# A change to a kernel

A Trainium2 kernel in Tile for eight cores. Each change is traced through the code before it is run; then its result is given, and at the end why.

## The inputs

From the reference program:

~~~python
D_MODEL = 2048
BATCH = 1
SEQ = 512
DEPTH = 1
EPS = 1e-6
MLA_HEADS = 8
QK_NOPE_DIM = 128
QK_ROPE_DIM = 64
V_HEAD_DIM = 128
QK_HEAD_DIM = QK_NOPE_DIM + QK_ROPE_DIM
Q_LORA_RANK = 512
KV_LORA_RANK = 512
MLA_WIDTH = MLA_HEADS * V_HEAD_DIM
CONV_GROUPS = 8
CONV_GROUP_DIM = 128
CONV_WIDTH = CONV_GROUPS * CONV_GROUP_DIM
MIX_WIDTH = MLA_WIDTH + CONV_WIDTH
CONV_KERNEL = 3
ROPE_THETA = 10000.0
Q_BLOCK = 128
IN_SPLITS = (Q_LORA_RANK, KV_LORA_RANK, QK_ROPE_DIM, CONV_WIDTH, CONV_WIDTH, CONV_WIDTH)
IN_WIDTH = sum(IN_SPLITS)
D_FF = 5632
kernel_name = "hymba_mla_shortconv_convffn_encoder_block"
_first_inputs = setup_float32
_narrow_inputs = setup_float32
~~~

The reference program's inputs, by name, type and shape, before any split over the cores:

~~~text
x: bfloat16 [1, 512, 2048]
attn_norm_g: bfloat16 [1, 2048]
w_in: bfloat16 [1, 2048, 4160]
q_a_norm_g: bfloat16 [1, 512]
kv_a_norm_g: bfloat16 [1, 512]
w_q_b: bfloat16 [1, 512, 1536]
w_kv_b: bfloat16 [1, 512, 2048]
sc_conv_w: bfloat16 [1, 3, 1024]
out_norm_attn_g: bfloat16 [1, 1024]
out_norm_conv_g: bfloat16 [1, 1024]
w_o: bfloat16 [1, 2048, 2048]
ffn_norm_g: bfloat16 [1, 2048]
w_ffn_up: bfloat16 [1, 2048, 11264]
ffn_conv_w: bfloat16 [1, 3, 11264]
ffn_conv_b: bfloat16 [1, 11264]
w_ffn_down: bfloat16 [1, 5632, 2048]
final_norm_g: bfloat16 [2048]
~~~

## The kernel

This version passes the check below. Lines that stand in the diff are not repeated here, as marked.

~~~python
import math
import ml_dtypes
import numpy as np
from concourse import bass, mybir
BF = mybir.dt.bfloat16
F32 = mybir.dt.float32
HF = mybir.dt.float16
ACTF = mybir.ActivationFunctionType
OP = mybir.AluOpType
AX = mybir.AxisListType
PE = mybir.EngineType.PE
SP = mybir.EngineType.SP
EPS = 1e-6
S8 = ("core_a", "core_b", "hbm")
GROUPS = [list(range(8))]
NT = 4
def input_shard_spec():
    return {
        "x": (None, S8, None),
        "w_q_b": (None, None, S8),
        "w_kv_b": (None, None, S8),
        "sc_conv_w": (None, None, S8),
        "out_norm_attn_g": (None, S8),
        "out_norm_conv_g": (None, S8),
        "w_o": (None, None, S8),
        "ffn_norm_g": (None, S8),
        "w_ffn_down": (None, None, S8),
        "final_norm_g": (S8,),
    }
def _tables():
    pos = np.arange(512, dtype=np.float32)
    inv = (1.0 / (10000.0 ** (np.arange(0, 64, 2, dtype=np.float32) / 64))).astype(np.float32)
    ang = pos[None, :] * inv[:, None]
    cos, sin = np.cos(ang), np.sin(ang)
    rope = np.concatenate([cos, cos, -sin, sin], axis=0)
    eye = np.eye(128, dtype=np.float32)
    dup = np.zeros((128, 128), np.float32)
    for k in range(128):
        dup[k, k % 64] = 1.0
        dup[k, k % 64 + 64] = 1.0
    return np.concatenate([eye, dup], axis=1).astype(ml_dtypes.bfloat16), rope.astype(np.float16)
def kernel(tc, ins, outs):
    nc = tc.nc
    out = outs[0]
    V, A, G, T = nc.vector, nc.scalar, nc.gpsimd, nc.tensor
    x = ins["x"]
    w_in = ins["w_in"]
    def dep(later, earlier):
        tc.add_manual_dep(
            later.ins,
            earlier.ins.name,
            mybir.DependencyInfo(mybir.DependencyClass.Sync, mybir.DependencyReason.DATA),
            reason="load order",
        )
    from contextlib import ExitStack
# ... lines 56 to 62 stand in the diff
            return ps.tile(shape, dt, name=name, tag="small", bufs=2)
        tabb = cp.tile([128, 256], BF, name="tabb")
        eye = tabb[:, 0:128]
        dup = tabb[:, 128:256]
        ropet = cp.tile([128, 512], HF, name="ropet")
        rope = ropet[:]
        onesb = cp.tile([128, 128], BF, name="onesb")
# ... lines 70 to 79 stand in the diff
        uv = [cp.tile([128, 16, c], BF, name=f"uv{i}") for i, c in enumerate(UC)]
        wd = cp.tile([128, 5, 8, 256], BF, name="wd")
        wdh = cp.tile([128, 4, 256], BF, name="wdh")
        gfin = cp.tile([128, 256], BF, name="gfin")
        r3 = [cp.tile([128, 8, 516], BF, name=f"r3{h}") for h in range(2)]
        x2 = cp.tile([128, NT, 256], F32, name="x2")
        r2b = cp.tile([128, 512], F32, name="r2b")
        p1 = tc.sbuf_pool(name="p1", bufs=1)
        q1 = p1.__enter__()
        xT = [q1.tile([128, 8, 512], BF, name=f"xT{i}") for i in range(2)]
        rC = q1.tile([128, 8, 66], BF, name="rC")
        xra = q1.tile([64, 8, 256], BF, name="xra")
        xr = q1.tile([128, NT, 256], BF, name="xr")
        xo2 = q1.tile([64, 2048], BF, name="xo2")
        wg = [q1.tile([128, 16, 128], BF, name=f"wg{i}") for i in range(2)]
        wq = q1.tile([128, 4, 256], BF, name="wq")
        wkv = q1.tile([128, 4, 256], BF, name="wkv")
        payx = [q1.tile([128, 512], BF, name=f"payx{i}") for i in range(2)]
        payc = q1.tile([128, 66], BF, name="payc")
        pay1 = q1.tile([128, 512], HF, name="pay1")
        r1 = q1.tile([128, 8, 512], HF, name="r1")
        pays = q1.tile([128, 8], BF, name="pays")
        rs = q1.tile([128, 8, 8], BF, name="rs")
        payk = q1.tile([128, 64], HF, name="payk")
        rk = q1.tile([128, 8, 64], HF, name="rk")
        payy = [q1.tile([128, 260], BF, name=f"payy{h}") for h in range(2)]
        ry = [q1.tile([128, 8, 260], BF, name=f"ry{h}") for h in range(2)]
        payo = [q1.tile([128, 260], BF, name=f"payo{h}") for h in range(2)]
        ro = [q1.tile([128, 8, 260], BF, name=f"ro{h}") for h in range(2)]
        pay3 = [q1.tile([128, 516], BF, name=f"pay3{h}") for h in range(2)]
        rx2 = q1.tile([128, 512], F32, name="rx2")
        rx4 = q1.tile([128, NT], F32, name="rx4")
        gcol = q1.tile([128, 1], F32, name="gcol")
        ropeo = q1.tile([128, 64], F32, name="ropeo")
        roperx = q1.tile([128, 64], F32, name="roperx")
        csq = q1.tile([128, 512], BF, name="csq", tag="csq")
        qa_ = q1
        xo = qa_.tile([128, 1024], BF, name="xo", tag="xo")
        wc = qa_.tile([128, 16, 128], BF, name="wc", tag="wc")
        wkr = qa_.tile([128, 16, 128], BF, name="wkr", tag="wkr")
        sqj = qa_.tile([128, 1024], BF, name="sqj", tag="sqj")
        tab_np, rope_np = _tables()
        tab_d = nc.inline_tensor(tab_np, name="tabs")
        rope_d = nc.inline_tensor(rope_np, name="ropes")
        for h in range(2):
            nc.sync.dma_start(out=xo[64 * h:64 * h + 64, :], in_=x[0, :, h * 1024:(h + 1) * 1024])
        A.dma_start(out=tabb[:], in_=tab_d[:, :])
        A.dma_start(out=garow[:], in_=ins["attn_norm_g"][0].rearrange("(k p) -> k p", p=128))
        spid = nc.sync.partition_id()
        gpid = nc.gpsimd.partition_id()
        def win(off):
            return w_in[0, :, bass.ds(spid * 128 + off, 128)].rearrange("(k p) c -> p k c", p=128)
# ... lines 132 to 142 stand in the diff
        cc = es.enter_context(ExitStack())
        c1 = cc.enter_context(tc.collective(replica_groups=GROUPS, shared_outs=[b[:] for b in shared], sems=13))
        def hilo(dst, src, n):
            V.tensor_copy(dst[:, 0:n], src)
            return V.tensor_tensor(dst[:, n:2 * n], src, dst[:, 0:n], OP.subtract)
        def sumr(dst, rcv, n):
            V.tensor_reduce(dst, rcv.rearrange("p r (s t) -> p t r s", s=2), AX.XY, OP.add)
        def bcast(coll, i, dst, src, pat):
            inc = coll.remote_dma_broadcast_einops(dst[:], src[:], remote_sem=coll.sems[i], repeat=pat)
            coll.wait_inc(coll.sems[i], inc, acquire=[dst[:]])
            return coll.last_trigger
        P2 = "R p f -> S p R f"
        def rsqrt(dst, src):
            G.tensor_tensor(dst, src, mhalf[0:src.shape[0], 0:src.shape[-1]], OP.pow)
        def bc(name, r, dst, pool):
            hl = pool.tile([128, 2 * NT], BF, name=f"hl_{name}")
            hilo(hl[:], r, NT)
            for t in range(NT):
                for s in range(2):
                    T.matmul(dst[:, t * 128:(t + 1) * 128], hl[:, s * NT + t:s * NT + t + 1].to_broadcast([128, 128]), eye,
                             start=(s == 0), stop=(s == 1))
        pg = small("pg", [128, 16], BF)
        T.transpose(pg[:], garow[:], eye[0:16, 0:16])
        V.tensor_copy(ga[:], pg[:])
        for i in range(2):
            pt = acc(f"pt{i}", BF, 512)
            for b in range(4):
                kk = i * 4 + b
                T.transpose(pt[:, b * 128:(b + 1) * 128], xo[:, kk * 128:(kk + 1) * 128], eye)
            V.tensor_tensor(
                payx[i][:].rearrange("p (h b t) -> p b h t", h=2, b=4),
                pt[:].rearrange("p (b h t) -> p b h t", b=4, h=2),
                ga[:].rearrange("p (h b) -> p b h", h=2)[:, i * 4:i * 4 + 4, :].unsqueeze(3).to_broadcast([128, 4, 2, 64]),
                OP.mult,
            )
            bcast(c1, 10 + i, xT[i], payx[i], P2)
        ssx = q1.tile([128, 1], F32, name="ssx")
        A.activation(sqj[:], xo[:], ACTF.Square, accum_out=ssx[:])
        sxh = q1.tile([128, 2], BF, name="sxh")
        hilo(sxh[:], ssx[:], 1)
        pss = small("pss", [128, 1])
        for s in range(2):
            T.matmul(pss[:], dup, sxh[:, s:s + 1], start=(s == 0), stop=(s == 1))
        mse = q1.tile([128, 1], F32, name="mse")
        V.tensor_scalar(mse[:], pss[:], 1.0 / 2048, EPS, OP.mult, OP.add)
        rxo = q1.tile([128, 1], F32, name="rxo")
        rsqrt(rxo[:], mse[:])
        V.tensor_copy(payc[:, 64:65], rxo[:])
        V.tensor_copy(payc[:, 65:66], rxo[:])
        prx = small("prx", [128, 64])
        T.matmul(prx[:], payc[0:64, 64:65].to_broadcast([64, 128]), eye[0:64, 0:64], start=True, stop=True)
        lastx = V.tensor_copy(payc[:, 0:64], prx[:])
        bcast(c1, 0, rC, payc, P2)
        rxb = rC[:, :, 0:64]
        pv = small("pv", [128, 15], BF)
        T.transpose(pv[:], vrow[:], eye[0:15, 0:15])
        V.tensor_copy(vec[:], pv[:])
# ... lines 200 to 205 stand in the diff
            return xT[b // 4][:, :, c0:c0 + 64]
# ... lines 207 to 267 stand in the diff
        A.copy(qn[:], pqn[:])
        pqa = acc("pqa")
# ... lines 270 to 314 stand in the diff
            T.matmul(ss[:], qa[:, c], rk[:].rearrange("p r c -> p (r c)"), start=False, stop=True)
            V.tensor_reduce(mx[:, t:t + 1], ss[:], AX.X, OP.max)
# ... lines 317 to 356 stand in the diff
            hs = slice(h * 256, (h + 1) * 256)
# ... lines 358 to 388 stand in the diff
            nn = sums_ap.shape[2] // 2
            tmp = qb.tile([128, nn], F32, name=f"st_{tag}")
            sumr(tmp[:], sums_ap, nn)
            V.tensor_scalar(tmp[:], tmp[:], 1.0 / n, EPS, OP.mult, OP.add)
            rsqrt(dst, tmp[:])
        xc = qb.tile([128, NT, 256], F32, name="xc")
# ... lines 395 to 435 stand in the diff
                in_=w_dn[0].rearrange("(r q) c -> q r c", q=704)[j * 128:(j + 1) * 128])
        for half in range(2):
            nc.sync.dma_start(
                out=wdh[64 * half:64 * half + 64, :, :],
# ... lines 440 to 453 stand in the diff
        ar = [q2.tile([128, 8, 512], BF, name=f"ar{j}") for j in range(6)]
        r4 = [q2.tile([128, 8, 260], BF, name=f"r4{t}") for t in range(NT)]
        av = [q2.tile([128, 512], BF, name=f"av{j}") for j in range(6)]
        pay4 = [q2.tile([128, 260], BF, name=f"pay4{t}") for t in range(NT)]
        c2 = es.enter_context(tc.collective(
            replica_groups=GROUPS, shared_outs=[b[:] for b in ar + r4], sems=10))
        prs = [q2.tile([128, 514], BF, name=f"prs{i}") for i in range(3)]
        for i in range(3):
# ... lines 462 to 516 stand in the diff
            o = pd[t // 2][:, (t % 2) * 256:(t % 2) * 256 + 256]
            if j < 5:
                T.matmul(o, ar[j][:, r, t * 128:(t + 1) * 128], wd[:, j, r, :], start=first, stop=last,
                         skip_group_check=True)
# ... lines 521 to 530 stand in the diff
            s3 = q2.tile([128, 256], BF, name=f"s3{t}", tag="s3", bufs=2)
            s4 = q2.tile([128, 1], F32, name=f"s4{t}")
            A.activation(s3[:], x3[:], ACTF.Square, accum_out=s4[:])
            V.tensor_tensor(pay4[t][:, 0:256], x3[:], gfin[:], OP.mult)
            hilo(pay4[t][:, 256:258], s4[:], 1)
            V.memset(pay4[t][:, 258:260], 0.0)
            bcast(c2, 6 + t, r4[t], pay4[t], P2)
            st = q2.tile([128, 1], F32, name=f"fs{t}")
            sumr(st[:], r4[t][:, :, 256:258], 1)
            V.tensor_scalar(st[:], st[:], 1.0 / 2048, EPS, OP.mult, OP.add)
            rf = q2.tile([128, 1], F32, name=f"rf{t}")
            G.tensor_tensor(rf[:], st[:], mhalf[:, 0:1], OP.pow)
            ot = q2.tile([128, 8, 256], BF, name=f"ot{t}", tag="ot", bufs=2)
            V.tensor_scalar(ot[:], r4[t][:, :, 0:256], rf[:], None, OP.mult)
            nc.sync.dma_start(out=out[0, t * 128:(t + 1) * 128, :], in_=ot[:].rearrange("p r c -> p (r c)"))
~~~

## The check

Each version is built for the chip and then run in the instruction-level simulator with its race detector on. The run must end, and the outputs must be finite and agree with the reference within bounds. A version can fail by a data race, a semaphore race, a deadlock, NaN or inf, wrong values, a read of memory that it has not written, or a refusal by the build. The simulator fills memory that was never written with NaN and refuses most reads of bytes that still belong to an earlier tile. Tile gives a tile its slot at its first write; tiles of one tag take their slots in the order in which the code first writes them, while other ready work may be reordered; a deadlock over slots is found when the kernel is built.

## Change 1, to the kernel above

~~~diff
--- before.py
+++ after.py
@@ -56,7 +56,7 @@
     with ExitStack() as es:
         cp = es.enter_context(tc.sbuf_pool(name="cp", bufs=1))
         ps = es.enter_context(tc.psum_pool(name="ps", bufs=1))
-        es.enter_context(tc.manual_schedule(engines={PE, SP}))
+        es.enter_context(tc.manual_schedule(engines={PE, SP, mybir.EngineType.Activation, mybir.EngineType.DVE, mybir.EngineType.Pool}))
         def acc(name, dt=F32, n=512):
             return ps.tile([128, n], dt, name=name, tag="acc", bufs=6)
         def small(name, shape, dt=F32):
@@ -70,10 +70,12 @@
         mhalf = cp.tile([128, 8], F32, name="mhalf")
         garow = cp.tile([16, 128], BF, name="garow")
         vrow = cp.tile([15, 128], BF, name="vrow")
-        urow = cp.tile([44, 128], BF, name="urow")
+        urow = cp.tile([8, 640], BF, name="urow")
+        mrow = cp.tile([4, 128], BF, name="mrow")
         ga = cp.tile([128, 16], F32, name="ga")
         vec = cp.tile([128, 15], F32, name="vec")
         uvec = cp.tile([128, 44], F32, name="uvec")
+        um = uvec[:, 40:44]
         wo = cp.tile([128, 16, 256], BF, name="wo")
         UC = (256, 448)
         ug = [cp.tile([128, 16, c], BF, name=f"ug{i}") for i, c in enumerate(UC)]
@@ -132,11 +134,19 @@
         nc.sync.dma_start(out=wc[:], in_=win(0))
         A.dma_start(out=vrow[0:4, :], in_=ins["q_a_norm_g"][0].rearrange("(k p) -> k p", p=128))
         A.dma_start(out=vrow[4:8, :], in_=ins["kv_a_norm_g"][0].rearrange("(k p) -> k p", p=128))
-        A.dma_start(out=ropet[:], in_=rope_d[:, :])
-        A.dma_start(out=vrow[8:9, :], in_=ins["out_norm_attn_g"][:, :])
-        A.dma_start(out=vrow[9:10, :], in_=ins["out_norm_conv_g"][:, :])
-        A.dma_start(out=vrow[10:12, :], in_=ins["ffn_norm_g"][0].rearrange("(k p) -> k p", p=128))
-        A.dma_start(out=vrow[12:15, :], in_=ins["sc_conv_w"][0])
+        nc.sync.dma_start(out=ropet[:], in_=rope_d[:, :])
+        nc.sync.dma_start(out=vrow[8:9, :], in_=ins["out_norm_attn_g"][:, :])
+        nc.sync.dma_start(out=vrow[9:10, :], in_=ins["out_norm_conv_g"][:, :])
+        nc.sync.dma_start(out=vrow[10:12, :], in_=ins["ffn_norm_g"][0].rearrange("(k p) -> k p", p=128))
+        nc.sync.dma_start(out=vrow[12:15, :], in_=ins["sc_conv_w"][0])
+        cw = ins["ffn_conv_w"][0].rearrange("t (h c) -> t h c", h=2)
+        cb = ins["ffn_conv_b"][0].rearrange("(h c) -> h c", h=2)
+        for tap in range(4):
+            src = cw[tap] if tap < 3 else cb
+            nc.sync.dma_start(out=urow[2 * tap:2 * tap + 2, :], in_=src[:, bass.ds(spid * 704, 640)])
+        for h in range(2):
+            nc.sync.dma_start(out=mrow[0:3, 64 * h:64 * h + 64], in_=cw[:, h, bass.ds(spid * 704 + 640, 64)])
+            nc.sync.dma_start(out=mrow[3:4, 64 * h:64 * h + 64], in_=cb[h:h + 1, bass.ds(spid * 704 + 640, 64)])
         V.memset(onesb[:], 1.0)
         V.memset(mhalf[:], -0.5)
         shared = [xT[0], xT[1], rC, r1, rs, rk, ry[0], ry[1], ro[0], ro[1], r3[0], r3[1], xra]
@@ -200,6 +210,10 @@
         goa, goc, gf = vec[:, 8:9], vec[:, 9:10], vec[:, 10:12]
         scw = vec[:, 12:15]
         G.tensor_copy(gcol[:], vec[:, bass.ds(gpid, 1)])
+        pw = small("pw", [128, 256])
+        for i in range(18):
+            T.matmul(pw[:], eye, tabb[:], start=True, stop=True, skip_group_check=True)
+        V.tensor_copy(mse[:], pw[:, 0:1])
         def xk(k):
             h, b = divmod(k, 8)
             c0 = (h * 4 + b % 4) * 64
@@ -207,61 +221,85 @@
         KORD = [0, 1, 2, 3, 8, 9, 10, 11, 4, 5, 6, 7, 12, 13, 14, 15]
         d = nc.sync.dma_start(out=wkv[:], in_=ins["w_kv_b"][0].rearrange("(k p) c -> p k c", p=128))
         dep(d, lastx)
-        nc.sync.dma_start(out=wq[:, :, 0:192], in_=ins["w_q_b"][0].rearrange("(k p) c -> p k c", p=128))
+        nc.sync.dma_start(out=wkr[:, :, 0:64], in_=w_in[0, :, 1024:1088].rearrange("(k p) c -> p k c", p=128))
+        for hh in range(2):
+            V.tensor_copy(rx4[64 * hh:64 * hh + 64, :], rC[64 * hh:64 * hh + 64, hh:8:2, 64])
         pc = acc("pc")
         for n, k in enumerate(KORD):
             T.matmul(pc[:], wc[:, k, :], xk(k), start=(n == 0), stop=(n == 15))
         pc3 = pc[:].rearrange("p (r t) -> p r t", r=8)
-        lastc = V.scalar_tensor_tensor(pay1[:].rearrange("p (r t) -> p r t", r=8), pc3, gcol[:], rxb, OP.mult, OP.mult)
+        A.activation(csq[:], pc[:], ACTF.Square)
+        V.scalar_tensor_tensor(pay1[:].rearrange("p (r t) -> p r t", r=8), pc3, gcol[:], rxb, OP.mult, OP.mult)
         bcast(c1, 1, r1, pay1, P2)
-        A.activation(csq[:], pc[:], ACTF.Square)
-        for hh in range(2):
-            V.tensor_copy(rx4[64 * hh:64 * hh + 64, :], rC[64 * hh:64 * hh + 64, hh:8:2, 64])
         pcs = small("pcs", [128, NT])
         for t in range(NT):
             T.matmul(pcs[:, t:t + 1], csq[:, t * 128:(t + 1) * 128], onesb[:, 0:1], start=True, stop=True)
         scs = q1.tile([128, NT], F32, name="scs")
         V.tensor_tensor(scs[:], pcs[:], rx4[:], OP.mult)
         V.tensor_tensor(scs[:], scs[:], rx4[:], OP.mult)
-        hilo(pays[:], scs[:], NT)
+        lasts = hilo(pays[:], scs[:], NT)
         bcast(c1, 2, rs, pays, P2)
-        d = nc.sync.dma_start(out=wkr[:, :, 0:64], in_=w_in[0, :, 1024:1088].rearrange("(k p) c -> p k c", p=128))
-        dep(d, lastc)
-        nc.sync.dma_start(out=wg[0][:], in_=win(1088 + 1024))
+        d = nc.sync.dma_start(out=wq[:, :, 0:192], in_=ins["w_q_b"][0].rearrange("(k p) c -> p k c", p=128))
+        dep(d, lasts)
+        G.tensor_copy(ropeo[:], ropet[:, bass.ds(gpid * 64, 64)])
+        V.tensor_tensor(roperx[:], ropeo[:], payc[:, 0:64], OP.mult)
+        V.tensor_copy(wkr[:, :, 64:96], wkr[:, :, 32:64])
+        V.tensor_copy(wkr[:, :, 96:128], wkr[:, :, 0:32])
+        pk = small("pk", [128, 64])
+        for k in range(16):
+            h, b = divmod(k, 8)
+            c0 = (h * 4 + b % 4) * 64
+            T.matmul(pk[:], wkr[:, k, :], payx[b // 4][:, c0:c0 + 64], start=(k == 0), stop=(k == 15))
+        kro = q1.tile([128, 64], HF, name="kro")
+        V.tensor_tensor(kro[:], pk[:], roperx[:], OP.mult)
+        pk2 = small("pk2", [128, 64])
+        T.matmul(pk2[:], dup, kro[:], start=True, stop=True)
+        lastk = V.tensor_copy(payk[:], pk2[:])
+        bcast(c1, 3, rk, payk, P2)
+        G.tensor_tensor(rx2[:].rearrange("p (r t) -> p r t", r=8), rxb, rxb, OP.mult)
+        d = nc.sync.dma_start(out=wg[0][:], in_=win(1088 + 1024))
+        dep(d, lastk)
         nc.sync.dma_start(out=wg[1][:], in_=win(1088 + 2048))
         wg.append(q1.tile([128, 16, 128], BF, name="wg2", tag="wc"))
         nc.sync.dma_start(out=wg[2][:], in_=win(1088))
         nc.sync.dma_start(out=xo2[:], in_=x[0, :, :])
-        G.tensor_copy(wq[:, :, 192:224], wq[:, :, 160:192])
-        G.tensor_copy(wq[:, :, 224:256], wq[:, :, 128:160])
-        G.tensor_copy(wkr[:, :, 64:96], wkr[:, :, 32:64])
-        G.tensor_copy(wkr[:, :, 96:128], wkr[:, :, 0:32])
-        G.tensor_copy(ropeo[:], ropet[:, bass.ds(gpid * 64, 64)])
-        V.tensor_tensor(roperx[:], ropeo[:], payc[:, 0:64], OP.mult)
         pz = {}
-        def conv_mm(i):
-            pz[i] = acc(f"pz{i}")
-            for n, k in enumerate(KORD):
+        def conv_mm(i, n0=0, n1=16):
+            if i not in pz:
+                pz[i] = acc(f"pz{i}")
+            for n in range(n0, n1):
+                k = KORD[n]
                 T.matmul(pz[i][:], wg[i][:, k, :], xk(k), start=(n == 0), stop=(n == 15))
-        def pz3(i):
-            return pz[i][:].rearrange("p (r t) -> p r t", r=8)
         qb = q1
         qn = qb.tile([128, 512], HF, name="qn")
         qa = qb.tile([128, 512], HF, name="qa")
         kn = qb.tile([128, 512], HF, name="kn")
         vv = qb.tile([128, NT, 128], BF, name="vv")
+        ssq = qb.tile([128, 2, NT], F32, name="ssq")
+        ssq8 = ssq[:].rearrange("p a b -> p (a b)")
+        rqk = qb.tile([128, 2, NT], F32, name="rqk")
+        rqs = qb.tile([128, NT], F32, name="rqs")
+        rkv = rqk[:, 1, :]
         pkn = acc("pkn")
         for k in range(4):
             T.matmul(pkn[:], wkv[:, k, 0:128], r1[:, 4 + k, :], start=(k == 0), stop=(k == 3))
-        ssq = qb.tile([128, 2, NT], F32, name="ssq")
         for i in range(2):
             sumr(ssq[:, i, :], rs[:, 4 * i:4 * i + 4, :], NT)
-        ssq8 = ssq[:].rearrange("p a b -> p (a b)")
         V.tensor_scalar(ssq8, ssq8, 1.0 / 512, EPS, OP.mult, OP.add)
-        rqk = qb.tile([128, 2, NT], F32, name="rqk")
         rsqrt(rqk[:].rearrange("p a b -> p (a b)"), ssq8)
-        rqs = qb.tile([128, NT], F32, name="rqs")
-        rkv = rqk[:, 1, :]
+        pvv = acc("pvv")
+        for t in range(NT):
+            for k in range(4):
+                T.matmul(pvv[:, t * 128:(t + 1) * 128], r1[:, 4 + k, t * 128:(t + 1) * 128], wkv[:, k, 128:256],
+                         start=(k == 0), stop=(k == 3))
+        prkv = acc("prkv")
+        bc("rkv", rkv, prkv, qb)
+        V.tensor_scalar(rqs[:], rqk[:, 0, :], 1.0 / math.sqrt(192.0), None, OP.mult)
+        rkvb = qb.tile([128, 512], F32, name="rkvb", tag="rkvb")
+        A.copy(rkvb[:], prkv[:])
+        V.tensor_copy(wq[:, :, 192:224], wq[:, :, 160:192])
+        V.tensor_copy(wq[:, :, 224:256], wq[:, :, 128:160])
+        V.tensor_tensor(kn[:], pkn[:], rkvb[:], OP.mult)
         pqn = acc("pqn")
         for k in range(4):
             T.matmul(pqn[:], wq[:, k, 0:128], r1[:, k, :], start=(k == 0), stop=(k == 3))
@@ -270,45 +308,22 @@
         for k in range(4):
             T.matmul(pqa[:], wq[:, k, 128:256], r1[:, k, :], start=(k == 0), stop=(k == 3))
         V.tensor_tensor(qa[:], pqa[:], rope, OP.mult)
-        prkv = acc("prkv")
-        bc("rkv", rkv, prkv, qb)
-        rkvb = qb.tile([128, 512], F32, name="rkvb", tag="rkvb")
-        A.copy(rkvb[:], prkv[:])
-        V.tensor_tensor(kn[:], pkn[:], rkvb[:], OP.mult)
-        V.tensor_scalar(rqs[:], rqk[:, 0, :], 1.0 / math.sqrt(192.0), None, OP.mult)
-        pvv = acc("pvv")
-        for t in range(NT):
-            for k in range(4):
-                T.matmul(pvv[:, t * 128:(t + 1) * 128], r1[:, 4 + k, t * 128:(t + 1) * 128], wkv[:, k, 128:256],
-                         start=(k == 0), stop=(k == 3))
         for t in range(NT):
             A.activation(vv[:, t, :], pvv[:, t * 128:(t + 1) * 128], ACTF.Copy, scale=rkv[:, t:t + 1])
-        pk = small("pk", [128, 64])
-        for k in range(16):
-            h, b = divmod(k, 8)
-            c0 = (h * 4 + b % 4) * 64
-            T.matmul(pk[:], wkr[:, k, :], payx[b // 4][:, c0:c0 + 64], start=(k == 0), stop=(k == 15))
-        kro = qa_.tile([128, 64], HF, name="kro")
-        V.tensor_tensor(kro[:], pk[:], roperx[:], OP.mult)
-        pk2 = small("pk2", [128, 64])
-        T.matmul(pk2[:], dup, kro[:], start=True, stop=True)
-        V.tensor_copy(payk[:], pk2[:])
-        bcast(c1, 3, rk, payk, P2)
-        G.tensor_tensor(rx2[:].rearrange("p (r t) -> p r t", r=8), rxb, rxb, OP.mult)
         inc = c1.remote_dma_broadcast_einops(xra[:], xo2[:], remote_sem=c1.sems[12], rearrange="R p (S c) -> S p R c")
         c1.wait_inc(c1.sems[12], inc, acquire=[xra[:]])
-        for hh in range(2):
-            G.tensor_copy(xr[64 * hh:64 * hh + 64, :, :], xra[:, hh:8:2, :])
-        conv_mm(0)
-        zs0 = qb.tile([128, 512], F32, name="zs0", tag="rkvb")
-        V.tensor_tensor(zs0[:], pz[0][:], rx2[:], OP.mult)
+        w_up = ins["w_ffn_up"]
+        def wup(base, c0, n):
+            return w_up[0, :, bass.ds(spid * 704 + base + c0, n)].rearrange("(k p) c -> p k c", p=128)
+        nc.sync.dma_start(out=wo[:], in_=ins["w_o"][0].rearrange("(k p) c -> p k c", p=128))
+        nc.sync.dma_start(out=ug[0][:], in_=wup(0, 0, 256))
         mx = qb.tile([128, NT], F32, name="mx")
         nb = qb.tile([128, NT], F32, name="nb")
         sm = qb.tile([128, NT], F32, name="sm")
         ri = qb.tile([128, NT], F32, name="ri")
         pr = [qb.tile([128, 512], BF, name=f"pr{t}") for t in range(NT)]
         pT = qb.tile([128, NT, 512], BF, name="pT", tag="wkr")
-        for t in range(NT):
+        def soft_a(t):
             ss = acc(f"ss{t}")
             c = slice(t * 128, (t + 1) * 128)
             T.matmul(ss[:], qn[:, c], kn[:], start=True, stop=False)
@@ -317,40 +332,68 @@
             V.scalar_tensor_tensor(nb[:, t:t + 1], mx[:, t:t + 1], -1.0, rqs[:, t:t + 1], OP.mult, OP.mult)
             A.activation(pr[t][:], ss[:], ACTF.Exp, bias=nb[:, t:t + 1], scale=rqs[:, t:t + 1],
                          accum_out=sm[:, t:t + 1])
+        def soft_b(t):
             V.reciprocal(ri[:, t:t + 1], sm[:, t:t + 1])
             V.tensor_scalar(pr[t][:], pr[t][:], ri[:, t:t + 1], None, OP.mult)
+        soft_a(0)
+        soft_a(1)
+        soft_b(0)
+        soft_a(2)
+        soft_b(1)
+        soft_a(3)
+        soft_b(2)
+        soft_b(3)
+        zs0 = qb.tile([128, 512], F32, name="zs0", tag="rkvb")
+        tp = qb.tile([128, 514], BF, name="tp")
+        cu = qb.tile([128, 512], F32, name="cu")
+        osq = qb.tile([128, 512], BF, name="osq")
+        conv_mm(0)
+        V.tensor_tensor(zs0[:], pz[0][:], rx2[:], OP.mult)
         conv_mm(1)
-        tp = qb.tile([128, 514], BF, name="tp")
         V.memset(tp[:, 0:1], 0.0)
         V.memset(tp[:, 513:514], 0.0)
-        cu = qb.tile([128, 512], F32, name="cu")
         V.tensor_tensor(tp[:, 1:513], pz[1][:], zs0[:], OP.mult)
-        A.activation(cu[:], tp[:, 1:513], ACTF.Copy, scale=scw[:, 1:2])
-        V.scalar_tensor_tensor(cu[:], tp[:, 0:512], scw[:, 0:1], cu[:], OP.mult, OP.add)
-        V.scalar_tensor_tensor(cu[:], tp[:, 2:514], scw[:, 2:3], cu[:], OP.mult, OP.add)
-        G.tensor_tensor(cu[:].rearrange("p (r t) -> p r t", r=8), cu[:].rearrange("p (r t) -> p r t", r=8), rxb, OP.mult)
-        osq = qb.tile([128, 512], BF, name="osq")
-        def pv_half(h):
-            for t in (2 * h, 2 * h + 1):
-                pp = acc("pp", BF, 512)
-                for k in range(NT):
-                    T.transpose(pp[:, k * 128:(k + 1) * 128], pr[t][:, k * 128:(k + 1) * 128], eye)
-                A.copy(pT[:, :, t * 128:(t + 1) * 128], pp[:].rearrange("p (k c) -> p k c", k=NT))
+        def pv_t(t):
+            pp = acc("pp", BF, 512)
+            for k in range(NT):
+                T.transpose(pp[:, k * 128:(k + 1) * 128], pr[t][:, k * 128:(k + 1) * 128], eye)
+            A.copy(pT[:, :, t * 128:(t + 1) * 128], pp[:].rearrange("p (k c) -> p k c", k=NT))
+        def pv_a(h):
             po = acc("po", F32, 256)
             hs = slice(h * 256, (h + 1) * 256)
             for k in range(NT):
                 T.matmul(po[:], vv[:, k, :], pT[:, k, hs], start=(k == 0), stop=(k == NT - 1))
             A.activation(osq[:, hs], po[:], ACTF.Square)
             V.tensor_scalar(payo[h][:, 0:256], po[:], goa, None, OP.mult)
+        def pv_b(h):
             pos = small("pos", [128, 2])
             for j in range(2):
                 t = 2 * h + j
                 T.matmul(pos[:, j:j + 1], osq[:, t * 128:(t + 1) * 128], onesb[:, 0:1], start=True, stop=True)
-            hilo(payo[h][:, 256:260], pos[:], 2)
+            last = hilo(payo[h][:, 256:260], pos[:], 2)
             bcast(c1, 4 + h, ro[h], payo[h], P2)
-        pv_half(0)
-        conv_mm(2)
-        pv_half(1)
+            return last
+        pv_t(0)
+        pv_t(1)
+        conv_mm(2, 0, 4)
+        pv_a(0)
+        A.activation(cu[:], tp[:, 1:513], ACTF.Copy, scale=scw[:, 1:2])
+        pv_t(2)
+        pv_t(3)
+        conv_mm(2, 4, 8)
+        lasto = pv_b(0)
+        d = nc.sync.dma_start(out=uv[0][:], in_=wup(5632, 0, 256))
+        dep(d, lasto)
+        V.scalar_tensor_tensor(cu[:], tp[:, 0:512], scw[:, 0:1], cu[:], OP.mult, OP.add)
+        V.scalar_tensor_tensor(cu[:], tp[:, 2:514], scw[:, 2:3], cu[:], OP.mult, OP.add)
+        cu3 = cu[:].rearrange("p (r t) -> p r t", r=8)
+        G.tensor_tensor(cu3, cu3, rxb, OP.mult)
+        pv_a(1)
+        conv_mm(2, 8, 12)
+        pv_b(1)
+        conv_mm(2, 12, 16)
+        for hh in range(2):
+            G.tensor_copy(xr[64 * hh:64 * hh + 64, :, :], xra[:, hh:8:2, :])
         yv = qb.tile([128, 512], BF, name="yv", tag="csq")
         ysq = qb.tile([128, 512], BF, name="ysq")
         for h in range(2):
@@ -358,31 +401,14 @@
             V.tensor_tensor(yv[:, hs], pz[2][:, hs], cu[:, hs], OP.mult)
             A.activation(ysq[:, hs], yv[:, hs], ACTF.Square)
             V.tensor_scalar(payy[h][:, 0:256], yv[:, hs], goc, None, OP.mult)
+        def y_b(h):
             pys = small("pys", [128, 2])
             for j in range(2):
                 t = 2 * h + j
                 T.matmul(pys[:, j:j + 1], ysq[:, t * 128:(t + 1) * 128], onesb[:, 0:1], start=True, stop=True)
-            lasty = hilo(payy[h][:, 256:260], pys[:], 2)
+            last = hilo(payy[h][:, 256:260], pys[:], 2)
             bcast(c1, 6 + h, ry[h], payy[h], P2)
-        nc.sync.dma_start(out=wo[:], in_=ins["w_o"][0].rearrange("(k p) c -> p k c", p=128))
-        w_up = ins["w_ffn_up"]
-        def wup(base, c0, n):
-            return w_up[0, :, bass.ds(spid * 704 + base + c0, n)].rearrange("(k p) c -> p k c", p=128)
-        nc.sync.dma_start(out=ug[0][:], in_=wup(0, 0, 256))
-        d = nc.sync.dma_start(out=uv[0][:], in_=wup(5632, 0, 256))
-        dep(d, lasty)
-        for kind, (name, nrow) in enumerate((("ffn_conv_w", 3), ("ffn_conv_b", 1))):
-            src = ins[name][0] if nrow == 3 else ins[name][:, :]
-            for half in range(2):
-                for tap in range(nrow):
-                    r0 = (3 * kind + tap) * 11 + 5 * half
-                    nc.sync.dma_start(
-                        out=urow[r0:r0 + 5, :],
-                        in_=src[tap, bass.ds(spid * 704 + 5632 * half, 640)].rearrange("(j c) -> j c", c=128))
-                    r1_ = (3 * kind + tap) * 11 + 10
-                    nc.sync.dma_start(
-                        out=urow[r1_:r1_ + 1, 64 * half:64 * half + 64],
-                        in_=src[tap:tap + 1, bass.ds(spid * 704 + 5632 * half + 640, 64)])
+            return last
         ra = qb.tile([128, NT], F32, name="ra")
         rc = qb.tile([128, NT], F32, name="rc")
         def stat(dst, sums_ap, n, tag):
@@ -395,41 +421,69 @@
         x2h = qb.tile([128, NT, 256], BF, name="x2h", tag="sqj")
         ss2 = qb.tile([128, NT], F32, name="ss2")
         sj2 = qb.tile([128, 256], BF, name="sj2")
-        for h in range(2):
-            h2 = slice(2 * h, 2 * h + 2)
-            stat(ra[:, h2], ro[h][:, :, 256:260], 1024, f"ra{h}")
-            pat = acc(f"pat{h}")
-            for j in range(2):
-                t = 2 * h + j
-                o = pat[:, j * 256:(j + 1) * 256]
-                for k in range(8):
-                    T.matmul(o, ro[h][:, k, j * 128:(j + 1) * 128], wo[:, k, :], start=(k == 0), stop=(k == 7))
-                V.scalar_tensor_tensor(xc[:, t, :], o, ra[:, t:t + 1], xr[:, t, :], OP.mult, OP.add)
-            stat(rc[:, h2], ry[h][:, :, 256:260], 1024, f"rc{h}")
-            pcv = acc(f"pcv{h}")
-            for j in range(2):
-                t = 2 * h + j
-                o = pcv[:, j * 256:(j + 1) * 256]
-                for k in range(8):
-                    T.matmul(o, ry[h][:, k, j * 128:(j + 1) * 128], wo[:, 8 + k, :], start=(k == 0), stop=(k == 7))
-                V.scalar_tensor_tensor(x2h[:, t, :], o, rc[:, t:t + 1], xc[:, t, :], OP.mult, OP.add)
-                A.activation(sj2[:], x2h[:, t, :], ACTF.Square, accum_out=ss2[:, t:t + 1])
-            p2 = acc("p2", BF, 512)
+        pat, pcv = {}, {}
+        def attn_stat(h):
+            stat(ra[:, 2 * h:2 * h + 2], ro[h][:, :, 256:260], 1024, f"ra{h}")
+        def conv_stat(h):
+            stat(rc[:, 2 * h:2 * h + 2], ry[h][:, :, 256:260], 1024, f"rc{h}")
+        def attn_wo(t):
+            h, j = divmod(t, 2)
+            if j == 0:
+                pat[h] = acc(f"pat{h}")
+            o = pat[h][:, j * 256:(j + 1) * 256]
+            for k in range(8):
+                T.matmul(o, ro[h][:, k, j * 128:(j + 1) * 128], wo[:, k, :], start=(k == 0), stop=(k == 7))
+            V.scalar_tensor_tensor(xc[:, t, :], o, ra[:, t:t + 1], xr[:, t, :], OP.mult, OP.add)
+        def conv_wo(t):
+            h, j = divmod(t, 2)
+            if j == 0:
+                pcv[h] = acc(f"pcv{h}")
+            o = pcv[h][:, j * 256:(j + 1) * 256]
+            for k in range(8):
+                T.matmul(o, ry[h][:, k, j * 128:(j + 1) * 128], wo[:, 8 + k, :], start=(k == 0), stop=(k == 7))
+            V.scalar_tensor_tensor(x2h[:, t, :], o, rc[:, t:t + 1], xc[:, t, :], OP.mult, OP.add)
+            A.activation(sj2[:], x2h[:, t, :], ACTF.Square, accum_out=ss2[:, t:t + 1])
+        p2 = {}
+        def x2_tr(t):
+            h, j = divmod(t, 2)
+            if j == 0:
+                p2[h] = acc(f"p2{h}", BF, 512)
             for f in range(2):
-                for j in range(2):
-                    t = 2 * h + j
-                    T.transpose(p2[:, f * 256 + j * 128:f * 256 + j * 128 + 128], x2h[:, t, f * 128:(f + 1) * 128], eye)
-            for f in range(2):
-                A.activation(pay3[h][:, f * 256:(f + 1) * 256], p2[:, f * 256:(f + 1) * 256], ACTF.Copy, scale=gf[:, f:f + 1])
-            last3 = hilo(pay3[h][:, 512:516], ss2[:, 2 * h:2 * h + 2], 2)
+                T.transpose(p2[h][:, f * 256 + j * 128:f * 256 + j * 128 + 128], x2h[:, t, f * 128:(f + 1) * 128], eye)
+        def x2_send(h):
+            A.activation(pay3[h][:, 0:256], p2[h][:, 0:256], ACTF.Copy, scale=gf[:, 0:1])
+            V.tensor_scalar(pay3[h][:, 256:512], p2[h][:, 256:512], gf[:, 1:2], None, OP.mult)
+            last = hilo(pay3[h][:, 512:516], ss2[:, 2 * h:2 * h + 2], 2)
             bcast(c1, 8 + h, r3[h], pay3[h], P2)
             for j in range(2):
                 t = 2 * h + j
-                V.scalar_tensor_tensor(x2[:, t, :], pcv[:, j * 256:(j + 1) * 256], rc[:, t:t + 1], xc[:, t, :], OP.mult, OP.add)
+                V.scalar_tensor_tensor(x2[:, t, :], pcv[h][:, j * 256:(j + 1) * 256], rc[:, t:t + 1], xc[:, t, :], OP.mult, OP.add)
+            return last
+        attn_stat(0)
+        y_b(0)
+        lasty = y_b(1)
+        d = nc.sync.dma_start(out=ug[1][:], in_=wup(0, 256, 448))
+        dep(d, lasty)
+        attn_wo(0)
+        attn_wo(1)
+        attn_stat(1)
+        attn_wo(2)
+        conv_stat(0)
+        conv_wo(0)
+        conv_wo(1)
+        x2_tr(0)
+        conv_stat(1)
+        attn_wo(3)
+        x2_tr(1)
+        x2_send(0)
+        conv_wo(2)
+        conv_wo(3)
+        x2_tr(2)
+        x2_tr(3)
+        last3 = x2_send(1)
         w_dn = ins["w_ffn_down"]
-        d = nc.sync.dma_start(out=ug[1][:], in_=wup(0, 256, 448))
+        d = nc.sync.dma_start(out=uv[1][:], in_=wup(5632, 256, 448))
         dep(d, last3)
-        nc.sync.dma_start(out=uv[1][:], in_=wup(5632, 256, 448))
         for j in range(5):
             nc.sync.dma_start(
                 out=wd[:, j, :, :],
@@ -440,14 +494,28 @@
                 in_=w_dn[0].rearrange("(m h q) c -> h q m c", h=2, q=704)[half, 640:704])
         nc.sync.dma_start(out=gfin[:], in_=ins["final_norm_g"][:].unsqueeze(0).to_broadcast([128, 256]))
         pu = small("pu", [128, 44], BF)
-        T.transpose(pu[:], urow[:], eye[0:44, 0:44])
+        for j in range(5):
+            T.transpose(pu[:, 8 * j:8 * j + 8], urow[:, j * 128:(j + 1) * 128], eye[0:8, 0:8])
+        T.transpose(pu[:, 40:44], mrow[:], eye[0:4, 0:4])
         V.tensor_copy(uvec[:], pu[:])
-        r2 = qb.tile([128, NT], F32, name="r2")
-        for h in range(2):
-            stat(r2[:, 2 * h:2 * h + 2], r3[h][:, :, 512:516], 2048, f"r2{h}")
+        r2 = cp.tile([128, NT], F32, name="r2")
+        r2hl = cp.tile([128, 8], BF, name="r2hl")
         pr2 = acc("pr2")
-        bc("r2", r2[:], pr2, cp)
-        A.copy(r2b[:], pr2[:])
+        def r2_stat(h):
+            h2 = slice(2 * h, 2 * h + 2)
+            tmp = cp.tile([128, 2], F32, name=f"st_r2{h}")
+            sumr(tmp[:], r3[h][:, :, 512:516], 2)
+            V.tensor_scalar(tmp[:], tmp[:], 1.0 / 2048, EPS, OP.mult, OP.add)
+            rsqrt(r2[:, h2], tmp[:])
+            hilo(r2hl[:, 4 * h:4 * h + 4], r2[:, h2], 2)
+        def r2_bc(h):
+            for j in range(2):
+                t = 2 * h + j
+                for s in range(2):
+                    c = 4 * h + 2 * s + j
+                    T.matmul(pr2[:, t * 128:(t + 1) * 128], r2hl[:, c:c + 1].to_broadcast([128, 128]), eye,
+                             start=(s == 0), stop=(s == 1))
+            A.copy(r2b[:, h * 256:(h + 1) * 256], pr2[:, h * 256:(h + 1) * 256])
         cc.close()
         p1.__exit__(None, None, None)
         q2 = es.enter_context(tc.sbuf_pool(name="p2", bufs=1, reuse_waits="tile"))
@@ -462,55 +530,77 @@
             V.memset(prs[i][:, 0:1], 0.0)
             V.memset(prs[i][:, 513:514], 0.0)
         cnt = [0]
-        def up_mm(j, gate):
-            pu_ = acc(f"pu{j}{int(gate)}")
+        def up_mm(j, gate, halves=(0, 1)):
+            if (j, gate) not in pus:
+                pus[(j, gate)] = acc(f"pu{j}{int(gate)}")
+            pu_ = pus[(j, gate)]
             if j < 5:
                 w = (ug if gate else uv)[0 if j < 2 else 1]
                 c0 = (j if j < 2 else j - 2) * 128
-                parts = [(0, 128, w, c0, 128)]
             else:
-                parts = [(0, 64, ug[1], 384, 64), (64, 128, uv[1], 384, 64)]
-            for h in range(2):
+                w, c0 = wmix, 0
+            for h in halves:
                 for k in range(16):
-                    if j < 5:
-                        T.matmul(pu_[:, h * 256:(h + 1) * 256], w[:, k, c0:c0 + 128], r3[h][:, k // 2, (k % 2) * 256:(k % 2) * 256 + 256],
-                                 start=(k == 0), stop=(k == 15))
-                    else:
-                        T.matmul(pu_[:, h * 256:(h + 1) * 256], wmix[:, k, :], r3[h][:, k // 2, (k % 2) * 256:(k % 2) * 256 + 256],
-                                 start=(k == 0), stop=(k == 15))
+                    T.matmul(pu_[:, h * 256:(h + 1) * 256], w[:, k, c0:c0 + 128], r3[h][:, k // 2, (k % 2) * 256:(k % 2) * 256 + 256],
+                             start=(k == 0), stop=(k == 15))
             return pu_
+        pus = {}
         wmix = q2.tile([128, 16, 128], BF, name="wmix")
-        G.tensor_copy(wmix[:, :, 0:64], ug[1][:, :, 384:448])
-        G.tensor_copy(wmix[:, :, 64:128], uv[1][:, :, 384:448])
-        def up_ew(pu_, vidx, name):
+        def up_ew(pu_, w0, w1, w2, bb, name):
             p = prs[cnt[0] % 3]
             cnt[0] += 1
             u = q2.tile([128, 512], F32, name=f"u_{name}", tag="u", bufs=4)
             V.tensor_tensor(p[:, 1:513], pu_[:], r2b[:], OP.mult)
-            A.activation(u[:], p[:, 1:513], ACTF.Identity, scale=uvec[:, 11 + vidx:12 + vidx],
-                         bias=uvec[:, 33 + vidx:34 + vidx])
-            V.scalar_tensor_tensor(u[:], p[:, 0:512], uvec[:, vidx:vidx + 1], u[:], OP.mult, OP.add)
-            V.scalar_tensor_tensor(u[:], p[:, 2:514], uvec[:, 22 + vidx:23 + vidx], u[:], OP.mult, OP.add)
+            A.activation(u[:], p[:, 1:513], ACTF.Identity, scale=w1, bias=bb)
+            V.scalar_tensor_tensor(u[:], p[:, 0:512], w0, u[:], OP.mult, OP.add)
+            V.scalar_tensor_tensor(u[:], p[:, 2:514], w2, u[:], OP.mult, OP.add)
             return u
         def silu(dst, src):
             A.activation(dst, src, ACTF.Silu)
         sg = {}
-        for js in ((0, 1), (2, 3), (4,)):
-            for j in js:
-                u = up_ew(up_mm(j, True), j, f"g{j}")
-                s = q2.tile([128, 512], BF, name=f"sg{j}", tag="sg", bufs=3)
-                silu(s[:], u[:])
-                sg[j] = s
-            for j in js:
-                u = up_ew(up_mm(j, False), 5 + j, f"v{j}")
-                V.tensor_tensor(av[j][:], u[:], sg[j][:], OP.mult)
-                bcast(c2, j, ar[j], av[j], P2)
-        u = up_ew(up_mm(5, True), 10, "m")
+        def taps(j, half):
+            return [uvec[:, 8 * j + 2 * q + half:8 * j + 2 * q + half + 1] for q in range(4)]
+        def gate_ew(j):
+            u = up_ew(pus[(j, True)], *taps(j, 0), f"g{j}")
+            s = q2.tile([128, 512], BF, name=f"sg{j}", tag="sg", bufs=3)
+            silu(s[:], u[:])
+            sg[j] = s
+        def val_ew(j):
+            u = up_ew(pus[(j, False)], *taps(j, 1), f"v{j}")
+            V.tensor_tensor(av[j][:], u[:], sg[j][:], OP.mult)
+            bcast(c2, j, ar[j], av[j], P2)
+        r2_stat(0)
+        up_mm(0, True, (0,))
+        up_mm(1, True, (0,))
+        r2_bc(0)
+        r2_stat(1)
+        up_mm(0, True, (1,))
+        r2_bc(1)
+        gate_ew(0)
+        up_mm(1, True, (1,))
+        gate_ew(1)
+        for j in (0, 1):
+            up_mm(j, False)
+            val_ew(j)
+        G.tensor_copy(wmix[:, :, 0:64], ug[1][:, :, 384:448])
+        G.tensor_copy(wmix[:, :, 64:128], uv[1][:, :, 384:448])
+        for j in (2, 3):
+            up_mm(j, True)
+            gate_ew(j)
+        for j in (2, 3):
+            up_mm(j, False)
+            val_ew(j)
+        up_mm(5, True)
+        u = up_ew(pus[(5, True)], um[:, 0:1], um[:, 1:2], um[:, 2:3], um[:, 3:4], "m")
         s = q2.tile([128, 512], BF, name="sg5", tag="sg", bufs=3)
         silu(s[64:128, :], u[0:64, :])
         V.tensor_tensor(av[5][64:128, :], u[64:128, :], s[64:128, :], OP.mult)
         inc = c2.remote_dma_broadcast_einops(ar[5][64:128], av[5][64:128], remote_sem=c2.sems[5], repeat=P2)
         c2.wait_inc(c2.sems[5], inc, acquire=[ar[5][64:128]])
+        up_mm(4, True)
+        gate_ew(4)
+        up_mm(4, False)
+        val_ew(4)
         G.tensor_copy(ar[5][0:64, 1:8:2, :], ar[5][64:128, 0:8:2, :])
         pd = [acc(f"pd{h}") for h in range(2)]
         def dn(t, j, r, first, last):
@@ -521,10 +611,17 @@
             else:
                 T.matmul(o, ar[5][:, 2 * r + 1, t * 128:(t + 1) * 128], wdh[:, r, :], start=first, stop=last,
                          skip_group_check=True)
+        started = set()
+        def dn_j(t, j, last=False):
+            for r in range(8 if j < 5 else 4):
+                dn(t, j, r, t not in started, last and r == (7 if j < 5 else 3))
+                started.add(t)
+        for j in (0, 1):
+            for t in range(NT):
+                dn_j(t, j)
         for t in range(NT):
-            for j in range(6):
-                for r in range(8 if j < 5 else 4):
-                    dn(t, j, r, j == 0 and r == 0, j == 5 and r == 3)
+            for j in (2, 3, 5, 4):
+                dn_j(t, j, j == 4)
             o = pd[t // 2][:, (t % 2) * 256:(t % 2) * 256 + 256]
             x3 = q2.tile([128, 256], F32, name=f"x3{t}", tag="x3", bufs=2)
             V.tensor_tensor(x3[:], o, x2[:, t, :], OP.add)
~~~

### Trace

1. Hunks in order.
- `manual_schedule` now lists all five compute queues.
- `urow` goes from [44,128] to [8,640]. `mrow` [4,128] and the view `um` are new.
- `ropet` and some `vrow` loads move to SP, and the `urow`/`mrow` loads move early.
- 18 dummy matmuls fill `pw` (tag "small").
- The `wkr`/`pk`/`payk` block, the `wq` load, `pvv` and `prkv` move. Softmax is split into `soft_a`/`soft_b`, and `conv_mm` takes ranges.
- pv, y, wo and x2 are cut into pieces. `r2`, `r2hl` and the `st_r2` tiles go to `cp`.
- `up_mm` takes halves and `wmix` is filled later. j=5 now precedes j=4.
- The down projection runs j 0,1 over all t, then per t the order 2,3,5,4.

2. Does in-order issue on every queue deadlock over "acc" (6 slots)? First writes run pt0, pt1, pc, pkn, pvv, prkv. Then pqn takes pt0's slot and pqa takes pt1's, both read by the payx multiplies.
- ss0 takes pc's slot, read by csq and pay1. ss1 takes prkv's, read by `rkvb`. ss2 and ss3 take pkn's and pqn's, read by kn and qn.
- pz0 and pz1 take pqa's and pvv's, read by qa and by the four `vv` copies printed before the softmax. The two pp tiles follow ss0 and ss1, pz2 follows ss2, po follows ss3, and the next two pp tiles follow pz0 and pz1.
- Later: the second po, then pat0, pat1, pcv0, p20, pcv1, p21, then pu0T, pu1T, pr2, pu0F and so on to pd0, pd1. In each case the previous tenant's last reader is printed before the new first write, so no queue waits for something behind itself.

3. "small" (2 slots): pg, pss, prx, pv, pw, pcs, pk, pk2, pos, pos, pys, pys, pu. pw is read by `V.tensor_copy(mse[:], pw[:, 0:1])` before pk, and pcs is read by `scs` before pk2. `mse` was already consumed by `rsqrt(rxo[:], mse[:])`, so overwriting it is a tracked write-after-read. Nothing is left open.

4. SBUF tags: pT (tag "wkr") is first written after the pk matmuls read wkr. zs0 (tag "rkvb") comes after kn. yv follows csq, and wg2 follows wc. sg (3 slots) goes sg0, sg1, sg2, then sg3 on sg0's slot after `val_ew(0)`, then sg5 and sg4. All old reads are printed earlier.

5. Are the new SP gates circular? wq waits on `lasts`, which needs csq, pcs and rx4. wg[0] waits on `lastk`, which needs wkr, payx, ropet and payc. uv[0] waits on `lasto`, which needs wg[2], queued before it. ug[1] waits on `lasty`, and uv[1] on `last3`; the latter needs wo, loaded before. No gate waits on a load queued behind it.

6. Are the tap indices right? `urow` row 2·tap+h, block j, transposes to `pu[:, 8j+2·tap+h]`, since each transpose writes 8 columns at 8j. `taps(j, half)` returns 8j+2q+half for q=0..3: w0, w1, w2, bias. j=4 ends at column 39. `mrow` gives columns 40..43, read as um 0..3 with bias last. Rows hold gate in 0:64 and value in 64:128, matching `wmix`. The transposes write even bf16 counts on 4-byte boundaries. This is consistent.

7. Are reads preceded by writes? `up_mm(5, True)` follows both `G.tensor_copy(wmix...)` lines. `pus` is defined before the first call. `r2hl` column 4h+2s+j is written by `hilo(r2hl[:, 4h:4h+4])` with hi then lo, so the index fits. `gate_ew(0)` reads all of r2b after `r2_bc(1)`. `dn` with j=5 reads ar[5] partitions 0:64, filled by the G copy before it.

8. Space near the limit, in bytes per partition. With 32-byte padding, cp is 4192 (tables, vectors, urow 1280, mrow 256) + wo 8192 + ug/uv 45056 + wd 20480 + wdh 2048 + gfin 512 + r3 16512 + x2 4096 + r2b 2048 + 128 = 103264. p1 comes to 110336, with tags shared. The sum is 213600 against about 208 KiB; the older text gives 212320. Without padding the new sum is about 212870, close to the limit. The usable size is stated only approximately, so this stays a real but undecided risk of refusal.

9. Split accumulation groups: is a partial sum ever disturbed? `conv_mm(2, 0, 4)` to `(2, 12, 16)` has pz2 in its own bank with one start at n=0, and nothing else writes that bank. `up_mm` half 0 runs k=0..15 to completion before half 1 starts, even where other banks come between. `r2_bc` finishes s=0,1 for each t before the next t. These survive.

10. Now the down projection. `pd = [acc(f"pd{h}") for h in range(2)]`: t=0 uses columns 0:256 of pd0 and t=1 columns 256:512, so both groups share one 2 KiB bank and all four quadrants. The start flag is `t not in started`, hence per t, not per bank. By hand:
- j=0,t=0: r=0 start, r=1..7 add. Columns 0:256 hold the j=0 sum and their bits are set.
- j=0,t=1: r=0 has start=True. The Trainium skill's PSUM page says a first matmul with the clearing flag resets the written-bits over the whole bank for the quadrants written, data untouched. So the bits of columns 0:256 are cleared.
- j=0,t=2 and t=3: the same in pd1, and t=3 clears t=2's bits.
- j=1,t=0,r=0: start=False, bits clear, so it overwrites. The eight j=0 products of t=0 are gone; r=1..7 then add.
- j=1,t=1: its own bits were set after its start, so it adds correctly.
- The last loop adds j=2,3,5,4 for each t, with nothing starting again.

11. Does anything close this? In the old loop t=0 ran through j=5,r=3 before t=1's start, so each group was complete when its neighbour's start came. The new loop leaves t=0 and t=2 open across that start. `skip_group_check=True` silences a check and changes no flag. The same PSUM page warns that two open groups in one bank may not both use the clearing flag, and that no error is raised. Queue order on TensorE makes this happen identically on every run.

12. Size of the error: x3 for t=0 and t=2, that is tokens 0..127 and 256..383, lacks the j=0 term, which is 1024 of 5632 hidden channels. The values stay finite and pass through the final norm. Half the rows lose about 18% of the feed-forward channels, which a bounded comparison should see unless that branch is small beside the residual.

13. Weighing. Slots, gates and indices hold on the printed lines. The space sum could refuse the build first, but hangs on padding and an approximate limit. The lost j=0 sums are certain under the stated PSUM rule. The forecast is finite but wrong output, with refusal for space second.

Verdict before the run: it gives wrong values (chance of passing: 23 in 100).

### Result

The version was refused by the build.

~~~text
ValueError: Not enough space for pool "p1" with 107.75 kb per partition, max_allocated=0 in MemoryType.SB. There was 107 kb per partition left
Pool allocated at kernel.py:107
~~~

## Trying a fix

Step 8's open risk is the fault: its 110336 bytes are the message's 107.75 kb for p1, and cp, enlarged by `urow` and `mrow`, leaves 107. At least 0.75 kb must go; `cu` can reuse dead `xo`'s 2048-byte slot. The lost sums of steps 10 and 11 are mended too.

~~~diff
--- before.py
+++ after.py
@@ -346,5 +346,5 @@
         zs0 = qb.tile([128, 512], F32, name="zs0", tag="rkvb")
         tp = qb.tile([128, 514], BF, name="tp")
-        cu = qb.tile([128, 512], F32, name="cu")
+        cu = qb.tile([128, 512], F32, name="cu", tag="xo")
         osq = qb.tile([128, 512], BF, name="osq")
         conv_mm(0)
@@ -615,6 +615,6 @@
         def dn_j(t, j, last=False):
             for r in range(8 if j < 5 else 4):
-                dn(t, j, r, t not in started, last and r == (7 if j < 5 else 3))
-                started.add(t)
+                dn(t, j, r, t // 2 not in started, last and r == (7 if j < 5 else 3))
+                started.add(t // 2)
         for j in (0, 1):
             for t in range(NT):
~~~

Pool p1 shrinks by 2 kb to 105.75 kb, below 107, and p2 needs about 101.8 kb. The last reads of `xo` are printed long before `cu` is first written, so no slot cycle arises. One start per pd bank clears all its bits; the first product of t=1 or t=3 then overwrites and later ones add. A hidden ordering fault in the five manual queues remains the main risk, smaller than the two mended faults. Chance of passing: 80 in 100.

The patched version passed the check.

The run confirms that the patched version builds, so both pools fit, and that its outputs agree; it was not run on a chip. The try's "at least 0.75 kb" came from the message: 107.75 kb for p1 against the 107 kb left. The patch cures the space fault and gives up nothing of the change: `cu` only reuses bytes that `xo` no longer needs. `ysq`, 1024 bytes, could have taken that slot instead. The start flag per bank rests on the PSUM rule; no run tested that hunk alone.

## Why change 1 failed

The deciding rule is that padded tiles of `cp` and `p1` together must fit in the SBUF space of a partition. The Trainium skill's SBUF page gives about 208 KiB usable, and the refusal agrees. Before the change the two pools took 101888 and 110432 bytes, 212320 in all, so about 500 bytes of slack protected these lines.

On a chip. The build refuses this version, so no program exists and nothing reaches a chip.

The trace in hindsight. Step 8 reached the right figures: 103264, 110336 and 213600 against about 208 KiB. It then set an unpadded sum of "about 212870" beside them and called the risk "real but undecided". Tile pads each SBUF tile to 32 bytes per partition, so the unpadded total was never available.

The same padded count puts the passing kernel inside the limit, so count and limit were consistent with a known pass. A growth of 1280 bytes against about 500 bytes of slack settles it from the printed tile shapes.

Step 13 then ranked the lost sums of step 10 above a refusal that stops the build first. Step 10's tracing of two open groups in one bank agrees with the Trainium skill's PSUM page, but no run executed those lines as the change wrote them. The patched version no longer has them: each bank of `pd` gets one start.

To carry over. When a change widens or adds resident SBUF tiles in a kernel within a few KiB of the limit, add up the padded bytes of all pools open at once, test the same count on the passing kernel, and rank an overrun ahead of any runtime fault.
